# A change to a kernel

A Trainium2 kernel in Tile for eight cores. Each change is traced through the code before it is run; then its result is given, and at the end why.

## The inputs

From the reference program:

~~~python
D_MODEL = 1024
BATCH = 1
SEQ = 512
DEPTH = 1
CHUNK = 64
EPS = 1e-6
GMLP_BLOCK = 128
GMLP_GROUPS = 4
GMLP_GROUP_DIM = 128
GMLP_WIDTH = GMLP_GROUPS * GMLP_GROUP_DIM
HG_HEADS = 8
HG_DK = 128
HG_DV = D_MODEL // HG_HEADS
HG_WIDTH = HG_HEADS * HG_DK
HG_VWIDTH = HG_HEADS * HG_DV
N_BRANCH = 2
D_FF = 4 * D_MODEL
IN_SPLITS = (GMLP_WIDTH, GMLP_WIDTH, HG_WIDTH, HG_WIDTH, HG_VWIDTH, HG_VWIDTH, D_MODEL, D_MODEL)
IN_COLS = sum(IN_SPLITS)
DEPTH_2 = 2
N_A = DEPTH_2 // 2
N_B = DEPTH_2 - N_A
N_HEADS = 16
HEAD_DIM = D_MODEL // N_HEADS
CONV_W = 3
D_FF_2 = 2816
Q_BLOCK = 128
_drawn_inputs = setup_float32
def setup_float32(seed=0):
    out = dict(first_inputs(seed))
    for name, value in second_inputs(seed + 1).items():
        if name != "x":
            out[name + "_2"] = value
    return out
def setup_float32(seed=0):
    import zlib
    import numpy as np
    out = dict(_drawn_inputs(seed))
    spreads = {}
    factors = {'gmlp_ln_g': 3.265,
     'gmlp_ln_b': 8.0,
     'gmlp_bs': 2.757,
     'hg_norm_g': 2.942,
     'attn_norm_2': 3.383,
     'ffn_norm_2': 5.384,
     'kv_norm_2': 28.985,
     'k_norm_2': 31.997,
     'q_norm_2': 27.439}
    for name, (base, spread) in spreads.items():
        noise = np.random.default_rng([zlib.crc32(name.encode()), seed]).standard_normal(out[name].shape)
        drawn = base * np.exp(spread * noise) if base else spread * noise
        out[name] = __import__('jax').numpy.asarray(drawn.astype(out[name].dtype))
    for name, factor in factors.items():
        out[name] = (out[name] * factor).astype(out[name].dtype)
    return out
def setup_inputs():
    return {k: jnp.asarray(v).astype(jnp.bfloat16) for k, v in setup_float32(0).items()}
~~~

## The kernel

This version passes the check below. Parts that the changes do not touch are left out, as marked.

~~~python
import concourse.bass as bass
from concourse import mybir
F32 = mybir.dt.float32
F16 = mybir.dt.float16
BF = mybir.dt.bfloat16
ACT = mybir.ActivationFunctionType
OP = mybir.AluOpType
AX = mybir.AxisListType
RG = [list(range(8))]
ALL8 = ("core_a", "core_b", "hbm")
EPS = 1e-6
def input_shard_spec():
# ... lines 13 to 39 left out
class Seg:
    def __init__(self, i, t0, W, prev):
        self.i, self.t0, self.W, self.prev = i, t0, W, prev
        self.NT, self.NC = W // 128, W // 32
        self.tiles = range(t0 // 128, (t0 + W) // 128)
class Kern:
    def __init__(self, tc, ins, out, es):
        self.tc, self.nc, self.ins, self.out, self.es = tc, tc.nc, ins, out, es
# ... lines 48 to 67 left out
    def ps(self, shape, dt=F32):
        return self.pp.tile(list(shape), dt, name="ps_%d" % self.id(), tag="ps", bufs=7)
    def warm(self, n):
        for _ in range(n):
            self.mm(self.wps[:], self.wrow[:, 0:128], self.wrow[:], True, True)
    def mm(self, out, lhsT, rhs, start, stop):
        return self.nc.tensor.matmul(out, lhsT, rhs, start=start, stop=stop)
    def kmm(self, out, wfn, rfn, n):
        for j in range(n):
            self.mm(out, wfn(j), rfn(j), j == 0, j == n - 1)
    def act(self, out, in_, f, **kw):
        return self.nc.scalar.activation(out, in_, f, **kw)
    def tt(self, out, a, b, op, eng=None):
        return (eng or self.nc.vector).tensor_tensor(out, a, b, op)
    def stt(self, out, in0, s, in1, op0, op1):
        return self.nc.vector.scalar_tensor_tensor(out, in0, s, in1, op0, op1)
    def ts(self, out, in0, s1, op0, s2=None, op1=OP.bypass, eng=None):
        return (eng or self.nc.vector).tensor_scalar(out, in0, s1, s2, op0, op1)
# ... lines 86 to 88 left out
    def block(self, stream="b", ag=0, st=(), agm=0):
        self.unblock()
        q = self.q = {"ag": [self.agt([128, 8, 256], F16, "ag") for _ in range(ag)],
                      "stag": [self.agt([128, 8, n], F32, "stag") for n in st],
                      "agm": [self.agt([64, 8, 512], F16, "agm") for _ in range(agm)]}
        outs = [t[:] for v in q.values() for t in v]
# ... lines 95 to 105 left out
    def gather(self, src, tag="ag"):
        o = self.q[tag].pop(0)
        self.xch(o[:], src, repeat="R p f -> S p R f")
        return o
    def a2a(self, src):
        o = self.q["ag"].pop(0)
        self.xch(o[:], src, rearrange="R p S f -> S p R f")
        return o
    def later(self, src, shape, name, parts=None):
        t = self.wp.tile(shape, BF, name=name)
        for dst, sr in (parts(t) if parts else [(t[:], src)]):
            self.pending.append((t, dst, sr))
# ... lines 118 to 129 left out
    def consts(self):
# ... lines 131 to 144 left out
        self.idb = cp.tile([128, 128], BF, name="idb")
        nc.vector.tensor_copy(self.idb[:], self.idf[:])
        self.idh = cp.tile([128, 128], F16, name="idh")
        nc.vector.tensor_copy(self.idh[:], self.idf[:])
        self.wps = self.pp.tile([128, 512], F32, name="wps", tag="warm", bufs=1)
# ... lines 150 to 152 left out
        self.ts(self.id32[:], self.idf[:], 32.0, OP.mult)
# ... lines 154 to 157 left out
    def consts2(self):
# ... lines 159 to 161 left out
        for r in range(4):
            s = slice(32 * r, 32 * r + 32)
# ... lines 164 to 168 left out
        self.cmask = cp.tile([128, 128], BF, name="cmask")
        nc.gpsimd.memset(self.cmask[:], 0.0)
        nc.gpsimd.affine_select(out=self.cmask[:], in_=self.cmask[:], compare_op=OP.is_ge, fill=-1e30, base=0,
# ... lines 172 to 176 left out
    def loads(self):
        nc, ins = self.nc, self.ins
# ... lines 179 to 182 left out
        for t in range(4):
            self.x4.append(self.load(ins["x"][0, 128 * t:128 * t + 128, :], [128, 1024], "x4_%d" % t, b1))
# ... lines 185 to 238 left out
        self.ffw(0)
    def load_g(self):
        p = self.ps((128, 8), BF)
        self.nc.tensor.transpose(p[:], self.gm8[:], self.idb[0:8, 0:8])
        self.g_mix = self.cp.tile([128, 8], F32, name="g_mix")
        self.act(self.g_mix[:], p[:], ACT.Copy)
    def loads1p(self):
        nc = self.nc
        self.vp = self.ps((128, 64 + 128), BF)
        nc.tensor.transpose(self.vp[:, 0:64], self.vr[:], self.idb[0:64, 0:64])
        nc.tensor.transpose(self.vp[:, 64:192], self.ws[:], self.idb[:])
    def loads1(self):
        nc, b1, p = self.nc, self.ap_, self.vp
        vc = self.cp.tile([128, 64], F32, name="vcol")
        nc.vector.tensor_copy(vc[:], p[:, 0:64])
        c = lambda i, n=128: vc[0:n, i:i + 1]
        self.g_hg, self.g_ffn, self.g_fin = c(0), c(1), c(2)
        self.g_f = [c(4), c(5)]
        self.cv_a = [c(6 + i) for i in range(3)]
        self.cv_f = [[[c(9 + 6 * m + 3 * l + i) for i in range(3)] for m in range(3)] for l in range(2)]
        self.g_kvo, self.g_q1o = c(27), c(28)
        self.kn_c = c(44)
        self.qn_c = self.cp.tile([128, 1], F32, name="qn_c")
        self.ts(self.qn_c[:], c(45), 0.125, OP.mult)
        self.g_ffn_h = self.cp.tile([128, 1], F32, name="g_ffn_h")
        self.ts(self.g_ffn_h[:], c(1), 0.5, OP.mult)
        self.g_ffn_h = self.g_ffn_h[:]
        self.gfa = self.cp.tile([128, 1], F32, name="gfa")
        self.tt(self.gfa[:], c(2), c(3), OP.mult)
        self.wsT = b1.tile([128, 128], BF, name="wsT")
        nc.vector.tensor_copy(self.wsT[:], p[:, 64:192])
        nc.vector.memset(self.wsT[64:128, 0:64], 0.0)
        self.ln_g = c(46, 64)
        self.ln_b = c(47, 64)
    def std(self, n, K, cols, pool=None):
        return self.load(self.ins[n][0].rearrange("(j p) n -> p j n", p=128), [128, K // 128, cols], "w_" + n, pool)
    def ffw(self, l):
        nc, pid = self.nc, self.pid
        fu, fd = self.ins["ffn_w_up_2"], self.ins["ffn_w_down_2"]
        self.wup.append([self.later(fu[l, :, bass.ds(pid * 352 + 2816 * i, 352)].rearrange("(j p) n -> p j n", p=128), [128, 8, 352], "wup%d%d" % (l, i)) for i in range(2)])
        self.wdn.append(self.later(None, [128, 3, 1024], "wdn%d" % l, lambda t: [
            (t[:, 0:2, :], fd[l, 0:256, :].rearrange("(j p) n -> p j n", p=128)), (t[0:96, 2, :], fd[l, 256:352, :])]))
    def loads2(self):
        nc, ins, pid = self.nc, self.ins, self.pid
        kv, qg = ins["w_kvf_2"], ins["b_w_qg_2"]
        ld = lambda src, n, c: self.later(src[:, bass.ds(pid * 128 + c, 128)].rearrange("(j p) n -> p j n", p=128), [128, 8, 128], n)
        raw = {"k": ld(kv, "wk", 0)}
        raw["v"] = self.later(None, [128, 8, 130], "wv", lambda t: [
            (t[:, :, 0:128], kv[:, bass.ds(pid * 128 + 1024, 128)].rearrange("(j p) n -> p j n", p=128)),
            (t[:, :, 128:130], kv[:, bass.ds(pid * 2 + 2048, 2)].rearrange("(j p) n -> p j n", p=128))])
        raw.update({"q": ld(qg[0], "wq", 0), "g": ld(qg[0], "wg", 1024)})
        self.wbout = self.later(ins["b_w_out_2"][0].rearrange("(j p) n -> p j n", p=128), [128, 8, 128], "wbout")
        self.ffw(1)
        self.fw = raw
    def rpow(self, ss, add, w, act=False):
        r, t = self.r([128, w], F32, "rs_r"), self.r([128, w], F32, "rs_t")
        if act:
            self.act(t[:], ss, ACT.Ln, bias=self.addc[add][:])
            self.act(r[:], t[:], ACT.Exp, scale=-0.5)
        else:
            self.ts(t[:], ss, add, OP.add)
            self.nc.gpsimd.tensor_tensor(r[:], t[:], self.nhalf[:, 0:w], OP.pow)
        return r
    def diag(self, s, r4):
        dg = self.r([128, s.NT, 128], F32R, "diag")
        self.tt(dg[:], self.idf[:].unsqueeze(1).to_broadcast([128, s.NT, 128]), r4.unsqueeze(2).to_broadcast([128, s.NT, 128]), OP.mult)
        return dg
    def spread(self, s, dg):
        p = self.ps((128, s.W))
        self.mm(p[:], self.c32[:], dg[:].rearrange("p a b -> p (a b)"), True, True)
        return p
    def rb1(self, s, act=False):
        s.r4 = self.rpow(self.sums(s)[:], 1024 * EPS, s.NT, act)
    def rb2(self, s):
        s.dg = self.diag(s, s.r4[:])
    def rb3(self, s):
# ... lines 315 to 325 stand in the diff
        yield
        xn = self.xt(s)
        def hsend(k):
            h = self.r([128, s.W], F16, "hsend")
            self.stt(h[:], p[:], g[k], s.xg[k][:], OP.mult, OP.add)
            return h[:]
        h0 = hsend(0)
        pre()
        s.h = self.gather(h0)
        if half:
            self.stt(xn[:], p[:], 0.5, s.x[:], OP.mult, OP.add)
        else:
            self.tt(xn[:], p[:], s.x[:], OP.add)
        s.x = xn
        sqs = []
        for sc in (None,) + tuple(more):
            sq = self.r([128, s.W], BF, "sq")
            self.act(sq[:], xn[:], ACT.Square, **({} if sc is None else {"scale": sc}))
            sqs.append(sq)
        yield
        if len(g) > 1 and s.prev:
            h1 = hsend(1)
        n = len(sqs)
        pst = self.ps((128, s.NT * n))
        for i, sq in enumerate(sqs):
            for t in range(s.NT):
                self.mm(pst[:, s.NT * i + t:s.NT * i + t + 1], sq[:, 128 * t:128 * t + 128], self.onesb[:, 0:1], True, True)
        st = self.r([128, s.NT * n], F32, "st_own")
        self.act(st[:], pst[:], ACT.Copy)
        s.ss = self.gather(st[:], "stag")
        if len(g) > 1:
            yield
            s.hq = self.gather(h1 if s.prev else hsend(1))
    def sends(self, A, B, warm1, warm2, warm3, *args, **kw):
        a, b = self.send(A, *args, **kw), self.send(B, *args, **kw)
        next(a)
        next(a)
        self.warm(warm1)
        next(b)
        next(a, None)
        next(b)
        self.warm(warm2)
        next(b, None)
        self.warm(warm3)
    def wmm(self, w, src):
        def mm(s):
            p, rhs = self.ps((128, s.W)), src(s)
            self.kmm(p[:], lambda j: w[:, j, :], lambda j: rhs[:, j, :], 8)
            return p
        return mm
    def sums(self, s):
        ss = self.r([128, s.ss.shape[2]], F32, "st_sum")
        self.nc.vector.tensor_reduce(ss[:], s.ss[:].rearrange("p r t -> p t r"), axis=AX.X, op=OP.add)
        return ss
    def rs(self, s):
        p = self.ps((128, s.W))
        self.kmm(p[:], lambda j: self.idh[:], lambda j: s.o[:, j, :], 8)
        return p
    def b1_in(self, s):
        nc = self.nc
        s.ss1 = self.r([128, s.NT], F32, "ss1")
        for k, t in enumerate(s.tiles):
            junk = self.r([128, 1024], BF, "junk")
            if k == 0:
                self.act(junk[:], self.x4[t][:], ACT.Square, accum_out=s.ss1[:, k:k + 1])
            else:
                nc.vector.tensor_tensor_reduce(junk[:], self.x4[t][:], self.x4[t][:], 1.0, 0.0, OP.mult, OP.add, s.ss1[:, k:k + 1])
    def b1_r1(self, s):
        s.r1 = self.rpow(s.ss1[:], 1024 * EPS, s.NT, True)
    def b1_dh(self, s):
        r1 = s.r1
        dh = s.dh = self.r([128, s.NT, 2, 128], BF, "dh")
        for k in range(s.NT):
            self.ts(dh[:, k, 0, :], self.id32[:], r1[:, k:k + 1], OP.mult)
            self.stt(dh[:, k, 1, :], self.id32[:], r1[:, k:k + 1], dh[:, k, 0, :], OP.mult, OP.subtract)
    def b1_hT(self, s, js):
        dh = s.dh
        if js[0] == 0:
            s.hT = self.a(s, [128, 8, s.W], F16, "hT")
        hT = s.hT
        for j in js:
            p = self.ps((128, s.W))
            for k, t in enumerate(s.tiles):
                for q in range(2):
                    self.mm(p[:, 128 * k:128 * k + 128], self.x4[t][:, 128 * j:128 * j + 128], dh[:, k, q, :], q == 0, q == 1)
            if j % 2 or j == 0:
                self.act(hT[:, j, :], p[:], ACT.Copy, scale=self.g_mix[:, j:j + 1])
            else:
                self.ts(hT[:, j, :], p[:], self.g_mix[:, j:j + 1], OP.mult)
# ... lines 415 to 418 left out
    def tproj(self, s, w, n):
        o = self.ps((128, s.NT, n))
        for t in range(s.NT):
            for j in range(8):
                self.mm(o[:, t, :], s.hT[:, j, 128 * t:128 * t + 128], w[:, j, :], j == 0, j == 7)
# ... lines 424 to 426 left out
    def zf_ev(self, s):
        s.zfc = self.a(s, [128, s.W], F32, "zfc")
        self.ts(s.zfc[:], s.zf[:], -40.0, OP.max)
# ... lines 430 to 432 left out
    def hg_C(self, s):
        C = s.C = self.a(s, [128, s.W], F32, "C")
        init = s.prev.C[:, s.prev.W - 1:s.prev.W] if s.prev else 0.0
        self.nc.vector.tensor_tensor_scan(C[:], self.onerow[:, 0:s.W], s.L[:], init, OP.mult, OP.add)
        s.C3 = self.v3(C)
        s.zl = self.r([128, s.W], F32, "zl")
        self.tt(s.zl[:], s.zfc[:], s.L[:], OP.add, self.nc.gpsimd)
    def hg_t(self, s):
        W, C3 = s.W, s.C3
        t1 = s.t1 = self.a(s, [128, W], F32, "hg1")
        self.tt(self.v3(t1), C3[:, :, 15:16].to_broadcast([128, s.NC, 32]), C3, OP.subtract)
        kx = self.r([128, W], F32, "kx")
        self.tt(kx[:], t1[:], s.zl[:], OP.add)
        s.kt0 = self.r([128, W], F32, "kt0")
        self.act(s.kt0[:], kx[:], ACT.Exp, scale=-1.0)
    def hg_v(self, s):
        s.v = self.a(s, [128, s.NT, 128], F32R, "v")
        self.act(s.v[:], s.zi[:], ACT.Copy)
    def hg_k(self, s):
        s.kt = self.a(s, [128, s.W], F32, "kt")
        self.ts(s.kt[:], s.kt0[:], 1e18, OP.min)
    def hg_d(self, s):
        NC, C3 = s.NC, s.C3
        dm = self.r([128, NC], F32, "dm")
        if s.prev:
            self.tt(dm[:, 0:1], s.prev.C3[:, s.prev.NC - 1, 15:16], C3[:, 0, 15:16], OP.subtract)
        else:
            self.nc.vector.memset(dm[:, 0:1], 0.0)
        self.tt(dm[:, 1:NC], C3[:, 0:NC - 1, 15], C3[:, 1:NC, 15], OP.subtract)
# ... lines 462 to 467 left out
    def zq_ev(self, s):
        s.zqc = self.a(s, [128, s.W], F32, "zqc")
        self.ts(s.zqc[:], s.zq[:], -40.0, OP.max)
    def hg_Lq(self, s):
        s.Lq = self.softplus_neg(s, s.zqc[:], "Lq")
    def hg_t1q(self, s):
        s.t1q = self.r([128, s.W], F32, "hg1q")
        self.tt(s.t1q[:], s.t1[:], s.Lq[:], OP.subtract)
# ... lines 476 to 481 left out
    def hg_qh(self, s):
        s.qh = self.a(s, [128, s.W], F32R, "qh")
        self.tt(self.v3(s.qh), self.v3(s.qt), s.dd[:].unsqueeze(2).to_broadcast([128, s.NC, 32]), OP.mult, self.nc.gpsimd)
    def zuv_mm(self, s):
        if not s.prev:
# ... lines 487 to 493 left out
    def b1_tanh(self, s):
        s.tg = self.a(s, [128, 2, s.W], F32, "tg")
        self.act(s.tg[:], s.gp[:], ACT.Tanh, scale=0.5)
# ... lines 497 to 500 left out
    def zo_ev(self, s, k):
        zoc = self.a(s, [128, s.W], F32, "zoc")
        self.ts(zoc[:], self.zo[:, k, :], -40.0, OP.max)
        s.zoc = zoc[:]
    def b1_x(self, s):
        p = self.ps((128, s.W), BF)
        for k, t in enumerate(s.tiles):
            self.nc.tensor.transpose(p[:, 128 * k:128 * k + 128], self.xown[:, t, :], self.idb[:])
        s.x = self.xt(s)
        self.act(s.x[:], p[:], ACT.Copy)
    def softplus_neg(self, s, z, name):
        e = self.r([128, s.W], F32, "spe")
        self.act(e[:], z, ACT.Exp, scale=-1.0)
# ... lines 514 to 518 left out
    def hg_kT(self, s):
# ... lines 520 to 524 left out
        self.act(s.kT[:], kTp[:], ACT.Copy)
    def hg_kv(self, s):
        NT, kT, v = s.NT, s.kT, s.v
        s.kvp = [self.ps((128, NT, 128)) for _ in range(4)]
        for t in range(NT):
            for r in range(4):
                q = slice(32 * r, 32 * r + 32)
                self.mm(s.kvp[r][:, t, :], kT[q, 128 * t:128 * t + 128], v[q, t, :], True, True)
    def hg_score(self, s):
        NT, kt, qt = s.NT, s.kt, s.qt
        s.A = self.ps((128, NT, 32))
        for c in range(s.NC):
            t, r = c // 4, c % 4
            self.mm(s.A[32 * r:32 * r + 32, t, :], kt[:, 32 * c:32 * c + 32], qt[:, 32 * c:32 * c + 32], True, True)
        s.Abd = self.a(s, [128, NT, 128], F32R, "Abd")
        self.nc.gpsimd.memset(s.Abd[:].bitcast(F32), 0.0)
    def hg_mask(self, s, r):
        q = slice(32 * r, 32 * r + 32)
        self.tt(s.Abd[q, :, q], s.A[q, :, :], self.tri[q, :].unsqueeze(1).to_broadcast([32, s.NT, 32]), OP.mult)
    def hg_state(self, s, c):
# ... lines 545 to 548 left out
        s.last = (lambda c: s.prev.T[:, s.prev.NC - 1, :] if c == 0 else T[:, c - 1, :])
        t, r = c // 4, c % 4
        if c == 0 and not s.prev:
            self.nc.vector.tensor_copy(T[:, 0, :], kvp[0][:, 0, :])
        else:
            self.stt(T[:, c, :], s.last(c), dd[:, c:c + 1], kvp[r][:, t, :], OP.mult, OP.add)
# ... lines 555 to 561 left out
    def hg_out(self, s):
# ... lines 563 to 565 left out
        for t in range(NT):
            self.mm(op_[:, 128 * t:128 * t + 128], v[:, t, :], Abd[:, t, :], True, False)
            for r in range(4):
                c = 4 * t + r
                if c or s.prev:
                    self.mm(op_[:, 32 * c:32 * c + 32], last(c), s.qh[:, 32 * c:32 * c + 32], False, r == 3)
        yield
        osq = self.r([128, W], BF, "sq")
        self.act(osq[:], op_[:], ACT.Square)
# ... lines 575 to 578 left out
        self.mm(oss[:], self.onesb[:], osq[:], True, True)
        yield
        lo = self.r([128, W], F32, "lo")
        self.act(lo[:], oss[:], ACT.Ln, scale=1.0 / 128, bias=self.epsc[:])
        yield
        ea = self.r([128, W], F32, "ea")
        self.stt(ea[:], lo[:], 0.5, s.Lo[:], OP.mult, OP.add)
        eb = self.r([128, W], F32, "eb")
        self.act(eb[:], ea[:], ACT.Exp, scale=-1.0)
        yield
        of = self.r([128, W], F16, "of")
        self.tt(of[:], og[:], eb[:], OP.mult)
        s.oag = self.gather(of[:])
    def gmlp_gelu(self):
# ... lines 593 to 595 left out
        self.act(self.gsq[64:128, :], self.zg[64:128, :].bitcast(F32), ACT.Square)
    def gmlp(self):
        nc, zg = self.nc, self.zg
        p = self.ps((128, 4, 66))
        sq = self.ps((128, 4))
        for t in range(4):
            q = slice(128 * t, 128 * t + 128)
            self.mm(p[:, t, :], zg[64:128, q], self.iz[64:128, :], True, True)
            self.mm(sq[:, t:t + 1], self.gsq[64:128, q], self.onesb[64:128, 0:1], True, True)
        st = self.r([128, 8], F32, "lnst")
        self.act(st[:, 4:8], sq[:], ACT.Copy)
        self.act(st[:, 0:4], p[:, :, 64], ACT.Copy)
# ... lines 608 to 610 left out
    def gmlp_gv(self):
        self.gv = self.ap_.tile([128, 4, 64], F32, name="gv")
        self.act(self.gv[:], self.gvp[:, :, 0:64], ACT.Copy)
    def gmlpD(self):
        rsp = self.ps((64, 128))
        self.mm(rsp[:], self.onesb[:, 0:64], self.wsT[:], True, True)
        self.lnD = self.ap_.tile([64, 128], F32, name="lnD")
        self.stt(self.lnD[:], rsp[:], self.ln_b, self.bsrow[:], OP.mult, OP.add)
    def gmlp2(self):
        nc, NT, gv = self.nc, 4, self.gv
        ln = self.r([128, 2 * NT], F32, "lnsum")
        nc.vector.tensor_reduce(ln[:], self.stg[:].rearrange("p r s -> p s r"), axis=AX.X, op=OP.add)
        mu = self.r([128, NT], F32, "mu")
        self.ts(mu[:], ln[:, 0:NT], 1.0 / 512, OP.mult)
        m2 = self.r([128, NT], F32, "m2")
        self.tt(m2[:], mu[:], mu[:], OP.mult)
# ... lines 627 to 629 left out
    def gmlp3(self):
        nc, NT, gv, mu, rl = self.nc, 4, self.gv, self.mu, self.rl
        n1 = self.r([128, NT, 64], F16, "n1")
        for t in range(NT):
            self.ts(n1[:, t, :], gv[:, t, :], mu[:, t:t + 1], OP.subtract, rl[:, t:t + 1], OP.mult)
        self.n1 = n1
    def gmlp4(self):
        NT, n1 = 4, self.n1
        mx = self.ps((64, 512))
        for t in range(NT):
            self.mm(mx[:, 128 * t:128 * t + 128], n1[:, t, :], self.wsT[:], True, True)
        mb = self.r([64, 512], F32, "mb")
        self.stt(mb[:].rearrange("p (t q) -> p t q", t=NT), mx[:].rearrange("p (t q) -> p t q", t=NT), self.ln_g,
                 self.lnD[:].unsqueeze(1).to_broadcast([64, NT, 128]), OP.mult, OP.add)
        gm = self.r([64, 512], F16, "gm")
        self.tt(gm[:], mb[:], self.zg[0:64, :].bitcast(F32), OP.mult)
        self.gmag = self.gather(gm[:], "agm")
    def b1_yb(self, s):
# ... lines 648 to 650 left out
        self.stt(s.mb2[:], s.tg[:, 1, :], 1.0, yb[:], OP.add, OP.mult)
    def b1_ya(self, s):
# ... lines 653 to 656 left out
        self.stt(ma[:], s.tg[:, 0, :], 1.0, ya[:], OP.add, OP.mult)
        mix = self.r([128, W], F16, "mix")
        self.tt(mix[:], ma[:], s.mb2[:], OP.add)
        if not s.prev:
            self.block(ag=4, st=[2, 2])
        s.mag = self.gather(mix[:])
    def evac(self, i, out, in_):
        if i % 2:
            self.act(out, in_, ACT.Copy)
        else:
            self.nc.vector.tensor_copy(out, in_)
    def ff1(self, s, ms):
        s.ffp = getattr(s, "ffp", [])
        for m in ms:
            p = self.ps((128, s.W))
            s.ffp.append(p)
            self.kmm(p[:], lambda j: self.wff1[:, j, 128 * m:128 * m + 128], lambda j: s.h[:, j, :], 8)
    def ff1_act(self, s):
        W = s.W
        s.ffa = a = self.a(s, [128, 4, W], F16, "ffact")
        for m in range(4):
            z = self.r([128, W], F32, "ffz")
            self.stt(z[:], s.ffp[m][:], 0.0, s.rb[:], OP.max, OP.mult)
            self.act(a[:, m, :], z[:], ACT.Square)
    def ff_pair(self, A, B):
        self.ff1(A, (0, 1))
        self.rb1(A)
        self.rb2(A)
        self.rb3(A)
# ... lines 686 to 689 left out
        self.rb2(B)
        self.rb3(B)
        self.ff1(B, (1, 2, 3))
        self.ff1_act(B)
    def ff2(self, s, mid={}):
        W, a = s.W, s.ffa
        parts = self.r2(s, [128, 8, W], F16, "parts")
        for d in range(8):
# ... lines 698 to 700 left out
            self.evac(d, parts[:, d, :], p[:])
        mid.get(8, int)()
        if not s.prev:
# ... lines 704 to 709 left out
    def l0_rr1(self, s):
# ... lines 711 to 713 left out
        self.stt(t[:], ss[:, 0:NT], EPS, ss[:, NT:2 * NT], OP.mult, OP.add)
# ... lines 715 to 717 left out
    def l0_rr3(self, s):
        p = self.spread(s, s.dg)
        s.rr2, s.rr = self.r([128, s.W], F32, "rr2"), self.r([128, s.W], F32, "rr")
        self.act(s.rr2[:], p[:], ACT.Square)
        self.act(s.rr[:], p[:], ACT.Copy)
    def l0_ch0(self, s, p1, p2):
        cs = self.r([128, s.W], F32, "cs")
        self.act(cs[:], p1[:], ACT.Copy)
        s.ch0 = self.r([128, s.W], F32, "ch0")
        self.tt(s.ch0[:], p2[:], cs[:], OP.mult)
    def l0_u1(self, s):
        W = s.W
        ch = s.ch = self.a(s, [128, 2 + W], F32, "ch")
        self.halo(s, ch[:, 0:2], s.prev and s.prev.ch[:, s.prev.W:s.prev.W + 2])
        self.tt(ch[:, 2:2 + W], s.ch0[:], s.rr2[:], OP.mult)
        s.cv0 = self.r([128, W], F32, "cv0")
        self.act(s.cv0[:], ch[:, 2:2 + W], ACT.Copy, scale=self.cv_a[2])
    def l0_bs(self, s, p0):
        s.bs = self.r([128, s.W], F32, "bs_")
        self.tt(s.bs[:], p0[:], s.rr[:], OP.mult)
    def l0_u2(self, s):
        W, ch, taps = s.W, s.ch, self.cv_a
        t1 = self.r([128, W], F32, "cv1")
        self.stt(t1[:], ch[:, 1:1 + W], taps[1], s.cv0[:], OP.mult, OP.add)
        cvo = self.r([128, W], F32, "cvo")
        self.stt(cvo[:], ch[:, 0:W], taps[0], t1[:], OP.mult, OP.add)
        s.u = self.r([128, W], F16, "uu")
        self.tt(s.u[:], cvo[:], s.bs[:], OP.mult)
    def l0_ug(self, s):
        if not s.prev:
# ... lines 748 to 758 left out
    def l0(self, A, B, sent):
# ... lines 760 to 766 left out
        next(sent)
        a0 = self.l0_mm(A, 0)
        self.l0_u1(A)
        next(sent)
        self.l0_bs(A, a0)
        self.l0_x1(A)
        next(sent, None)
# ... lines 774 to 782 left out
        self.scaled_x(A, self.g_f[0])
        mk = lambda s: self.send(s, self.wmm(self.waout, lambda s: s.uag), False, [self.g_f[0]])
        a, b = mk(A), mk(B)
        self.l0_rr3(B)
        next(a)
        self.l0_u1(B)
        b0 = self.l0_mm(B, 0)
        next(a)
        self.l0_bs(B, b0)
        next(a, None)
        self.l0_u2(B)
        self.l0_ug(B)
        self.warm(4)
        A.up = [self.up(A, 0, 0, 0)]
# ... lines 797 to 799 left out
        self.scaled_x(B, self.g_f[0])
        self.rb2(A)
        A.up.append(self.up(A, 0, 0, 1))
        next(b)
        self.rb3(A)
        next(b)
        A.up.append(self.up(A, 0, 0, 2))
        A.ag = [self.up(A, 0, 1, 0)]
        next(b, None)
    def halo(self, s, dst, src):
        if s.prev:
# ... lines 811 to 820 left out
    def ffn_am(self, s, m, p):
        W, n = s.W, self.FN[m]
        if m == 0:
            s.am = self.r2(s, [128, 3, 2 + W], F32, "am")
            for q, k in ((slice(0, 2), 128), (2, 96)):
                self.halo(s, s.am[0:k, q, 0:2], s.prev and s.prev.am[0:k, q, s.prev.W:s.prev.W + 2])
            s.cv = [self.r([128, W], F32, "cv%d" % k) for k in range(6)]
        self.tt(s.am[0:n, m, 2:2 + W], p[:], s.rb[0:n, :], OP.mult)
    def ffn_c1(self, s, l, m):
        n = self.FN[m]
        self.act(s.cv[m][0:n, :], s.am[0:n, m, 2:2 + s.W], ACT.Copy, scale=self.cv_f[l][m][2][0:n, :])
    def ffn_c2(self, s, l, m):
        W, am, cv, n, taps = s.W, s.am, s.cv, self.FN[m], self.cv_f[l][m]
        self.stt(cv[3 + m][0:n, :], am[0:n, m, 1:1 + W], taps[1][0:n, :], cv[m][0:n, :], OP.mult, OP.add)
        self.stt(cv[m][0:n, :], am[0:n, m, 0:W], taps[0][0:n, :], cv[3 + m][0:n, :], OP.mult, OP.add)
        self.act(cv[3 + m][0:n, :], cv[m][0:n, :], ACT.Silu)
        self.tt(cv[m][0:n, :], cv[3 + m][0:n, :], s.rb[0:n, :], OP.mult, self.nc.gpsimd)
    def ffn_gate(self, s, l, pg):
        W, cv = s.W, s.cv
        s.g = g = self.a(s, [128, 3, W], F16, "ffg%d" % l)
        for m, n in enumerate(self.FN):
            self.tt(g[0:n, m, :], pg[m][:], cv[m][0:n, :], OP.mult)
    def ffn_send(self, A, B, l, b):
        A.up = [self.up(A, l, 0, 0)]
        self.rb1(A)
        self.rb2(A)
        A.up += [self.up(A, l, 0, 1), self.up(A, l, 0, 2)]
        self.rb3(A)
        next(b)
        next(b)
        A.ag = [self.up(A, l, 1, 0)]
        next(b, None)
    def ffn_pair(self, A, B, l):
# ... lines 854 to 867 left out
        b.append(up(B, l, 0, 1))
        self.rb2(B)
        self.rb3(B)
        self.ffn_c2(A, l, 2)
        b.append(up(B, l, 0, 2))
        ag.append(up(A, l, 1, 2))
# ... lines 874 to 878 left out
        self.ffn_gate(A, l, ag)
        if l:
            self.xtoks(A)
        c1, c2 = [lambda m=m: self.ffn_c2(B, l, m) for m in (1, 2)]
        if l:
            self.down_last(A, 0)
            c1()
            self.down_last(A, 1)
            c2()
        else:
            self.down(A, 0, {2: c1, 4: c2}, (1, 1, 0, 1, 1, 0, 1, 0))
        bg += [up(B, l, 1, 1), up(B, l, 1, 2)]
        if l:
            self.xtoks(B)
        self.ffn_gate(B, l, bg)
    def down(self, s, l, mid={}, ev=(0, 1) * 4):
        W, g = s.W, s.g
        parts = self.r2(s, [128, 8, W], F16, "parts")
        dn = self.wdn[l]
        for d in range(8):
            mid.get(d, int)()
            p = self.ps((128, W))
            for m in range(3):
                n = 128 if m < 2 else 96
                self.mm(p[:], dn[0:n, m, 128 * d:128 * d + 128], g[0:n, m, :], m == 0, m == 2)
            self.evac(ev[d], parts[:, d, :], p[:])
        s.o = self.a2a(parts[:])
    def l1_tiles(self):
        A = self.ap_.tile
        self.nb = A([128, 2, 512], F32, name="nb")
        self.upto = A([128, 384], F32R, name="upto")
        u = self.upto[:].bitcast(F32)
        self.nc.gpsimd.memset(u[:, 0:128], 0.0)
        self.nc.gpsimd.memset(u[:, 128:384], 1.0)
        self.nc.gpsimd.affine_select(out=u[:, 128:256], in_=u[:, 128:256], compare_op=OP.is_ge, fill=0.0, base=0,
                                     pattern=[[1, 128]], channel_multiplier=-1)
        self.ones2 = A([128, 256], F32R, name="ones2")
        self.nc.gpsimd.memset(self.ones2[:].bitcast(F32), 1.0)
        self.kn = A([128, 512], F16, name="kn")
        self.vs = A([128, 4, 128], F16, name="vs")
    def l1_mm(self, s, nm, o):
        h = s.hq if nm in "qg" else s.h
        self.kmm(o, lambda j: self.fw[nm][:, j, :], lambda j: h[:, j, :], 8)
    def l1_km(self, s):
        s.pkq = [self.ps((128, s.W))]
        self.l1_mm(s, "k", s.pkq[0][:])
    def l1_qm(self, s):
        s.pkq.append(self.ps((128, s.W)))
        self.l1_mm(s, "q", s.pkq[1][:])
    def l1_vm(self, s):
        s.vp = self.ps((128, s.NT, 130))
        for t in range(s.NT):
            for j in range(8):
                self.mm(s.vp[:, t, :], s.h[:, j, 128 * t:128 * t + 128], self.fw["v"][:, j, :], j == 0, j == 7)
    def l1_gm(self, s):
        s.pg = self.ps((128, s.W))
        self.l1_mm(s, "g", s.pg[:])
    def l1_f(self, s):
        NT = s.NT
        fz, fb, fc, fe = [self.r([128, NT, 2], F32, "fz%d" % i) for i in range(4)]
        self.stt(fz[:], s.vp[:, :, 128:130], 32.0, s.r4[:].unsqueeze(2).to_broadcast([128, NT, 2]), OP.mult, OP.mult)
        self.tt(fb[:], fz[:], self.bfr[:].unsqueeze(1).to_broadcast([128, NT, 2]), OP.add)
        self.ts(fc[:], fb[:], -40.0, OP.max)
        self.act(fe[:], fc[:], ACT.Exp, scale=-1.0)
        s.fl = self.a(s, [128, NT, 2], F32R, "fl")
        self.act(s.fl[:], fe[:], ACT.Ln, bias=1.0)
    def l1_nbm(self, s):
        p = s.nbp = self.ps((128, 2, s.W))
        for hd in range(2):
            ts = [(s.fl[:, 0, hd:hd + 1], self.upto[:, 128:384]), (s.fl[:, 1, hd:hd + 1], self.upto[:, 0:256])]
            if s.prev:
                ts.append((s.prev.fs[:, hd:hd + 1], self.ones2[:]))
            for k, (f, u) in enumerate(ts):
                self.mm(p[:, hd, :], f.to_broadcast([128, 128]), u, k == 0, k == len(ts) - 1)
    def l1_nb(self, s):
# ... lines 954 to 964 stand in the diff
        s.pn.append(self.ps((128, s.W)))
        self.mm(s.pn[i][:], self.blk[:], s.sqz[i][:], True, True)
    def l1_e(self, s, i):
# ... lines 968 to 974 stand in the diff
        else:
            s.qn = self.a(s, [128, s.W], F16, "qn")
            self.stt(s.qn[:], s.z[1][:], self.qn_c[:], s.e[1][:], OP.mult, OP.mult)
    def l1_v(self, s):
        if not s.prev:
            s.fs = self.a(s, [128, 2], F32R, "fs")
            self.tt(s.fs[:], s.fl[:, 0, :], s.fl[:, 1, :], OP.add)
        NT = s.NT
        self.stt(self.vs[:, s.t0 // 128:s.t0 // 128 + NT, :], s.vp[:, :, 0:128], 32.0, s.r4[:].unsqueeze(2).to_broadcast([128, NT, 128]), OP.mult, OP.mult)
    def l1_g1(self, s):
        W = s.W
        gs = self.r([128, W], F32, "gs")
        self.tt(gs[:], s.pg[:], s.rb[:], OP.mult)
        s.gc = self.r([128, W], F32, "gc")
        self.ts(s.gc[:], gs[:], -40.0, OP.max)
    def l1_g2(self, s):
        W = s.W
        ge = self.r([128, W], F32, "ge")
        self.act(ge[:], s.gc[:], ACT.Exp, scale=-1.0)
        gl = self.r([128, W], F32, "gl")
        self.act(gl[:], ge[:], ACT.Ln, bias=1.0)
        s.sg = self.a(s, [128, W], F32, "sg")
        self.act(s.sg[:], gl[:], ACT.Exp, scale=-1.0)
    def l1_sm(self, s, ks=(0, 1)):
# ... lines 999 to 1009 stand in the diff
        n = 128 * (i + 1)
        if hd == 0:
            s.rsum = self.r([128, 2], F32, "sR")
# ... lines 1013 to 1019 stand in the diff
        self.act(P[:, 0:n], sc[:, 0:n], ACT.Exp, bias=nm[:], accum_out=s.rsum[:, hd:hd + 1])
        s.P.append(P)
        if hd == 1:
            s.sm = getattr(s, "sm", []) + [(s.P, s.rsum)]
    def l1_n(self, s, k):
        n = 128 * (s.tiles[k] + 1)
# ... lines 1026 to 1039 stand in the diff
            s.oT = self.r([128, s.W], F16, "oT")
# ... lines 1041 to 1047 stand in the diff
        for hd in range(2):
            hs = slice(64 * hd, 64 * hd + 64)
            for j in range(i + 1):
                self.mm(ot[hs, :], self.vs[:, j, hs], PT[hd][:, 128 * j:128 * j + 128], j == 0, j == i)
        self.tt(s.oT[:, q], s.sg[:, q], ot[:], OP.mult)
    def l1_send(self, s):
        if not s.prev:
            self.block(ag=4, st=[2, 2])
        s.oag = self.gather(s.oT[:])
    def l1_pair(self, A, B, b):
        self.l1_km(A)
        self.rb1(A)
        self.rb2(A)
        self.l1_vm(A)
        self.rb3(A)
        next(b)
        self.l1_z(A, 0)
        self.l1_f(A)
        next(b)
        self.l1_blk(A, 0)
        self.l1_qm(A)
        self.l1_nbm(A)
        next(b)
        self.l1_e(A, 0)
        self.l1_v(A)
        next(b, None)
        self.l1_z(A, 1)
        self.l1_gm(A)
# ... lines 1076 to 1136 stand in the diff
        for t in range(s.NT):
            self.nc.tensor.transpose(xp[:, 128 * t:128 * t + 128], s.x[:, 128 * t:128 * t + 128], self.idf[:])
        s.xtok = self.xt(s)
        self.act(s.xtok[:], xp[:], ACT.Copy)
    def down_last(self, s, t):
        g, dn = s.g, self.wdn[1]
        if t == 0:
            s.pl = self.r2(s, [128, 2, 8, 128], F16, "parts")
        parts = s.pl[:, t]
        for hf in range(2):
            p = self.ps((128, 512))
            for m in range(3):
                n = 128 if m < 2 else 96
                self.mm(p[:], g[0:n, m, 128 * t:128 * t + 128], dn[0:n, m, 512 * hf:512 * hf + 512], m == 0, m == 2)
            self.evac(hf, parts[:, 4 * hf:4 * hf + 4, :], p[:].rearrange("p (d c) -> p d c", d=4))
        self.xch(s.ol[:, t], parts, rearrange="R p S f -> S p R f")
    def fin1(self, s, t):
        p = self.ps((128, 128))
        self.kmm(p[:], lambda j: self.idh[:], lambda j: s.ol[:, t, j, :], 8)
        o = self.r([128, 128], BF, "fin")
        self.tt(o[:], p[:], s.xtok[:, 128 * t:128 * t + 128], OP.add)
        self.xch(s.gs[t][:], o[:], repeat="R p f -> S p R f")
    def last_tiles(self, *segs):
        outs = []
        for s in segs:
            s.ol = self.agt([128, 2, 8, 128], F16, "ag")
            s.gs = [self.agt([128, 8, 128], BF, "fin") for _ in range(s.NT)]
            outs += [s.ol[:]] + [g[:] for g in s.gs]
        self.unblock()
        self.bes, self.ncc = self.ES(), 0
        self.cc = self.bes.enter_context(self.tc.collective(replica_groups=RG, shared_outs=outs, sems=8, stream="b"))
    def fin2(self, s):
        for k, t in enumerate(s.tiles):
            (self.nc.scalar if k and s.prev else self.nc.sync).dma_start(
                self.out[0, 128 * t:128 * t + 128, :], s.gs[k][:].rearrange("p r c -> p (r c)"))
    def build(self, ExitStack):
        self.ES, self.bes = ExitStack, None
        segs = []
        for i, (t0, W) in enumerate(SEGS):
            segs.append(Seg(i, t0, W, segs[-1] if segs else None))
        def each(*fs):
            for f in fs:
                for s in segs:
                    f(s)
        with self.tc.manual_schedule():
            self.table("natural_log_exp_and_others")
            self.consts()
            self.warm(7)
            with self.tc.tile_pool(name="b1", bufs=1, reuse_waits="tile") as self.ap_:
                self.loads()
                A, B = segs
                self.all = Seg(9, 0, 512, None)
                self.b1_in(A)
                self.load_g()
                self.warm(9)
                self.b1_r1(A)
                self.b1_dh(A)
                self.b1_in(B)
                self.b1_hT(A, range(2))
                self.b1_r1(B)
                self.b1_hT(A, range(2, 8))
                self.zf_mm(A)
                self.zf_ev(A)
                self.zi_mm(A)
                self.b1_dh(B)
                self.hg_C(A)
                self.b1_hT(B, range(5))
                self.hg_t(A)
                self.b1_hT(B, range(5, 8))
                self.zq_mm(A)
                self.zf_mm(B)
                self.hg_k(A)
                self.hg_v(A)
                self.zq_ev(A)
                self.hg_kT(A)
                self.zi_mm(B)
# ... lines 1213 to 1231 left out
                nA, nB = (lambda: next(hA, None)), (lambda: next(hB, None))
# ... lines 1233 to 1244 left out
                self.act(eB[:], B.zoc, ACT.Exp, scale=-1.0)
# ... lines 1246 to 1268 left out
                for s in segs:
                    self.scaled_x(s, self.g_ffn)
                self.b1_ya(A)
                self.b1_ya(B)
                self.warm(5)
# ... lines 1274 to 1282 left out
            for s in segs:
                self.scaled_x(s, self.gfa[:])
            self.ff2(A)
            a, b = [self.send(s, self.rs, False, [self.gfa[:]], more=[self.g_fin]) for s in segs]
            n = lambda g, k=1: (lambda: [next(g, None) for _ in range(k)])
            self.ff2(B, {5: n(a, 2), 8: n(a)})
            self.warm(2)
            self.l0(A, B, b)
            self.ffn_pair(A, B, 0)
            for s in segs:
                self.scaled_x(s, self.g_kvo, self.g_q1o)
            a, b = [self.send(s, self.rs, False, [self.g_kvo, self.g_q1o], pre=lambda s=s: self.block(ag=2 if s.prev else 3, st=[2])) for s in segs]
            self.down(B, 0, {0: n(a, 2), 4: n(a)})
            next(a, None)
            next(a, None)
# ... lines 1298 to 1305 left out
            self.warm(1)
# ... lines 1307 to 1310 left out
~~~

## The check

Each version is built for the chip and then run in the instruction-level simulator with its race detector on. The run must end, and the outputs must be finite and agree with the reference within bounds. A version can fail by a data race, a semaphore race, a deadlock, NaN or inf, wrong values, a read of memory that it has not written, or a refusal by the build. The simulator fills memory that was never written with NaN and refuses most reads of bytes that still belong to an earlier tile. Tile gives a tile its slot at its first write; tiles of one tag take their slots in the order in which the code first writes them, while other ready work may be reordered; a deadlock over slots is found when the kernel is built.

## Change 1, to the kernel above

~~~diff
--- before.py
+++ after.py
@@ -315,11 +315,14 @@
         p = self.spread(s, s.dg)
         s.rb = self.r([128, s.W], F32, "rbc")
         self.act(s.rb[:], p[:], ACT.Copy)
-    def scaled_x(self, s, *gs):
+    def scaled_x(self, s, *gs, eng=None):
         s.xg = []
         for g in gs:
             xg = self.r([128, s.W], F32, "xg")
-            self.act(xg[:], s.x[:], ACT.Copy, scale=g)
+            if eng:
+                self.ts(xg[:], s.x[:], g, OP.mult, eng=eng)
+            else:
+                self.act(xg[:], s.x[:], ACT.Copy, scale=g)
             s.xg.append(xg)
     def send(self, s, mm, half, g, more=(), pre=int):
         p = mm(s)
@@ -954,11 +957,14 @@
         self.act(self.nb[:, :, s.t0:s.t0 + s.W], s.nbp[:], ACT.Copy)
     def l1_z(self, s, i):
         if i == 0:
-            s.z, s.sqz, s.e, s.pn = [], [], [], []
+            s.z, s.sqz, s.e, s.pn = [], [], {}, []
         z = self.r([128, s.W], F32, "zkq")
         self.tt(z[:], s.pkq[i][:], s.rb[:], OP.mult)
         sq = self.r([128, s.W], BF, "sqz")
-        self.act(sq[:], z[:], ACT.Square)
+        if s.prev:
+            self.tt(sq[:], z[:], z[:], OP.mult, None if i else self.nc.gpsimd)
+        else:
+            self.act(sq[:], z[:], ACT.Square)
         s.z.append(z)
         s.sqz.append(sq)
     def l1_blk(self, s, i):
@@ -968,7 +974,7 @@
         l, e = self.r([128, s.W], F32, "hn_l"), self.r([128, s.W], F32, "hn_e")
         self.act(l[:], s.pn[i][:], ACT.Ln, scale=1.0 / 64, bias=self.epsc[:])
         self.act(e[:], l[:], ACT.Exp, scale=-0.5)
-        s.e.append(e)
+        s.e[i] = e
     def l1_kq(self, s, i):
         if i == 0:
             self.stt(self.kn[:, s.t0:s.t0 + s.W], s.z[0][:], self.kn_c, s.e[0][:], OP.mult, OP.mult)
@@ -999,11 +1005,12 @@
         s.S = getattr(s, "S", {})
         for k in ks:
             i = s.tiles[k]
+            n = 128 * (i + 1)
+            both = None if s.prev else self.ps((128, 2, n))
             for hd in range(2):
                 hs = slice(64 * hd, 64 * hd + 64)
-                n = 128 * (i + 1)
-                S = s.S[k, hd] = self.ps((128, n))
-                self.mm(S[:], s.qn[hs, 128 * k:128 * k + 128], self.kn[hs, 0:n], True, False)
+                S = s.S[k, hd] = self.ps((128, n))[:] if s.prev else both[:, hd, :]
+                self.mm(S, s.qn[hs, 128 * k:128 * k + 128], self.kn[hs, 0:n], True, False)
                 self.mm(S[:, 128 * i:n], self.idb[:], self.cmask[:], False, True)
     def l1_s(self, s, k, hd):
         nc, i, S = self.nc, s.tiles[k], s.S[k, hd]
@@ -1013,7 +1020,7 @@
             s.P = []
         sc = self.r([128, 512], F32, "sS")
         m = self.r([128, 1], F32, "sM")
-        nc.vector.tensor_tensor_reduce(sc[:, 0:n], S[:], self.nb[:, hd, 0:n], 1.0, -3e38, OP.add, OP.max, m[:])
+        nc.vector.tensor_tensor_reduce(sc[:, 0:n], S, self.nb[:, hd, 0:n], 1.0, -3e38, OP.add, OP.max, m[:])
         nm = self.r([128, 1], F32, "sN")
         self.ts(nm[:], m[:], -1.0, OP.mult)
         P = self.r([128, 512], F16, "sP")
@@ -1026,14 +1033,13 @@
         P, rsum = s.sm[k]
         ri = self.r([128, 2], F32, "sI")
         self.nc.vector.reciprocal(ri[:], rsum[:])
-        s.tp = getattr(s, "tp", []) + [[]]
+        tp = self.ps((128, 2, n), F16)
+        s.tp = getattr(s, "tp", []) + [tp]
         for hd in range(2):
             Pn = self.r([128, 512], F16, "sPn")
             self.ts(Pn[:, 0:n], P[hd][:, 0:n], ri[:, hd:hd + 1], OP.mult)
-            tp = self.ps((128, n), F16)
             for j in range(s.tiles[k] + 1):
-                self.nc.tensor.transpose(tp[:, 128 * j:128 * j + 128], Pn[:, 128 * j:128 * j + 128], self.idh[:])
-            s.tp[k].append(tp)
+                self.nc.tensor.transpose(tp[:, hd, 128 * j:128 * j + 128], Pn[:, 128 * j:128 * j + 128], self.idh[:])
     def l1_o(self, s, k, ev):
         i = s.tiles[k]
         if k == 0:
@@ -1041,7 +1047,7 @@
         PT = []
         for hd in range(2):
             t = self.r([128, 512], F16, "sPT")
-            self.evac(ev[hd], t[:, 0:128 * (i + 1)], s.tp[k][hd][:])
+            self.evac(ev[hd], t[:, 0:128 * (i + 1)], s.tp[k][:, hd, :])
             PT.append(t)
         q = slice(128 * k, 128 * k + 128)
         ot = self.ps((128, 128))
@@ -1076,61 +1082,61 @@
         self.l1_kq(A, 0)
         self.l1_blk(A, 1)
         self.l1_e(A, 1)
-        self.l1_nb(A)
         self.l1_g1(A)
         self.l1_km(B)
-        self.l1_kq(A, 1)
         self.rb1(B, True)
         self.pump(9)
-        self.l1_sm(A)
+        self.l1_kq(A, 1)
+        self.l1_qm(B)
+        self.l1_nb(A)
+        self.rb2(B)
+        self.rb3(B)
         self.l1_g2(A)
-        self.rb2(B)
+        self.l1_vm(B)
+        self.l1_z(B, 0)
+        self.l1_z(B, 1)
+        self.l1_sm(A, (0,))
+        self.l1_f(B)
+        self.l1_blk(B, 0)
+        self.l1_blk(B, 1)
+        self.l1_sm(A, (1,))
         self.l1_s(A, 0, 0)
-        self.rb3(B)
+        self.l1_e(B, 1)
+        self.l1_e(B, 0)
+        self.l1_v(B)
+        self.l1_nbm(B)
+        self.l1_nb(B)
         self.l1_s(A, 0, 1)
-        self.l1_qm(B)
-        self.l1_z(B, 0)
-        self.l1_blk(B, 0)
         self.l1_s(A, 1, 0)
+        self.l1_kq(B, 1)
+        self.l1_kq(B, 0)
+        self.l1_gm(B)
         self.l1_s(A, 1, 1)
-        self.l1_vm(B)
-        self.l1_z(B, 1)
         self.l1_n(A, 0)
-        self.l1_e(B, 0)
-        self.l1_blk(B, 1)
-        self.l1_f(B)
+        self.l1_sm(B)
+        self.l1_s(B, 0, 0)
         self.l1_n(A, 1)
-        self.l1_e(B, 1)
-        self.l1_v(B)
-        self.l1_kq(B, 0)
-        self.l1_nbm(B)
-        self.l1_o(A, 0, (1, 0))
-        self.l1_kq(B, 1)
-        self.l1_nb(B)
+        self.l1_s(B, 0, 1)
+        self.l1_g1(B)
+        self.l1_o(A, 0, (0, 0))
+        self.l1_s(B, 1, 0)
         self.l1_o(A, 1, (1, 0))
         self.l1_send(A)
-        self.l1_sm(B)
-        self.l1_gm(B)
-        self.scaled_x(A, self.g_f[1])
-        self.l1_s(B, 0, 0)
-        self.l1_s(B, 0, 1)
-        self.l1_g1(B)
+        self.scaled_x(A, self.g_f[1], eng=self.nc.gpsimd)
+        self.l1_s(B, 1, 1)
+        self.l1_n(B, 0)
         self.l1_g2(B)
-        self.l1_s(B, 1, 0)
+        self.scaled_x(B, self.g_f[1], eng=self.nc.gpsimd)
         mk = lambda s: self.send(s, self.wmm(self.wbout, lambda s: s.oag), False, [self.g_f[1]])
         a, b = mk(A), mk(B)
+        self.l1_o(B, 0, (1, 0))
         next(a)
-        self.l1_s(B, 1, 1)
-        self.l1_n(B, 0)
+        self.l1_n(B, 1)
         next(a)
-        self.warm(2)
-        self.l1_n(B, 1)
-        self.l1_o(B, 0, (1, 0))
-        next(a, None)
         self.l1_o(B, 1, (1, 0))
         self.l1_send(B)
         self.table("silu_and_others")
-        self.scaled_x(B, self.g_f[1])
+        next(a, None)
         self.ffn_send(A, B, 1, b)
     def xtoks(self, s):
         xp = self.ps((128, s.W))
~~~

### Trace

1. The diff, hunk by hunk.
   - `scaled_x` gains `eng`; with it, `xg` is written by a tensor_scalar instead of an ACT Copy.
   - `l1_z`: `s.e` becomes a dict. For B the square `sqz` moves to GpSimd (i=0) or VectorE (i=1).
   - `l1_e` stores by index.
   - `l1_sm`/`l1_s`: for A, both heads' scores share one PSUM tile `(128, 2, n)`; `S` becomes an access pattern.
   - `l1_n`/`l1_o`: both heads' transposes share one F16 tile `(128, 2, n)`.
   - `l1_pair`: order changes for B's projections, scores, softmax and sends; `warm(2)` goes.

2. `scaled_x` on GpSimd. Reads `s.x` and `g_f[1]` = `c(5)`, a column of the SBUF tile `vcol`; writes SBUF `xg`. No PSUM operand, so the Trainium skill's ban on GpSimd in PSUM is not met. Each Q7 core reads and writes its own partitions. `s.x` of B was set in the previous `send`, second stage, before this point. Only two "xg" tiles are live, where `scaled_x(s, self.g_kvo, self.g_q1o)` over both segments already holds four. Closes.

3. `l1_z` for B. `self.tt(sq[:], z[:], z[:], OP.mult, ...)`: both inputs are the same F32 SBUF tile, hence one quadrant, with BF output in SBUF. For i=0 `None if i else self.nc.gpsimd` gives GpSimd; for i=1, VectorE. `z` is written by VectorE and read by GpSimd; Tile generates that wait. Legal.

4. Does the dict break an index? A runs `l1_e(A, 0)`, `l1_e(A, 1)`; B runs `l1_e(B, 1)`, then `l1_e(B, 0)`. `s.pn` is a list appended by `l1_blk(B, 0)` then `l1_blk(B, 1)`, both before either `l1_e`. `l1_kq` reads `s.e[0]` or `s.e[1]`, each written earlier. `s.z` is appended 0 then 1. `s.e[i] = e` closes it.

5. Shared score tile of A. Tiles i=0 and i=1 give n=128 and 256; 2 x 256 x 4 = 2048 bytes, exactly one bank. B has n=384 and 512 and keeps one tile per head. Head 0 issues start=True over columns 0..n, then the mask matmul with stop=True. Only then does head 1 issue start=True, which clears the bank's bits but no data. Head 0's group is already closed and gets no further matmul, so its sums stay. Values hold.

6. Question: do the two heads collide as different row tiles in one bank? Head 0 contracts partitions 0..63 and head 1 partitions 64..127. The skill's PSUM page warns that two TensorE writes from different row tiles into one bank may collide. The order on the engine is rows 0..63; `self.mm(S[:, 128 * i:n], self.idb[:], self.cmask[:], False, True)` on all 128 rows; rows 64..127; all 128 rows. The TensorE page says matmuls start and complete in program order, and the overlap is between disjoint row groups. The full-row matmul shares rows with both neighbours, so head 1 streams behind it and it behind head 0. The two half-array matmuls are never adjacent. The pair (64 rows, then 128 rows) in one bank was already there; the new adjacency (128 rows, then 64 rows) also shares rows. The remaining risk is a checker that treats the two halves pairwise.

7. Transpose tile. The largest n is 512: 2 x 512 x 2 bytes = 2048, one bank. Each transpose writes 128 F16 elements at unit step from an even, 4-byte-aligned start, so every pair is an aligned word. F16 transposes never accumulate, so cleared bits do not matter. `s.tp[k]` is appended in k order for A and B alike.

8. Question: `self.evac(ev[hd], ...)` with `(1, 0)` makes ACT read head 0 and VectorE read head 1 of one bank, which the PSUM page calls a collision even for two reads. These are two engines on one Tile tensor; Tile's bank tracking serializes any same-bank pair of engines within a tensor. `l1_o(A, 0, (0, 0))` uses VectorE alone. It costs time, not correctness.

9. PSUM slots, 7 under tag "ps", from `l1_pair`'s entry. First writes: 1 kA, 2 vpA, 3 spread A, 4 p of b, 5 pnA0, 6 qA, 7 nbpA, 8 pst, 9 pgA, 10 pnA1, 11 kB, 12 qB, 13 spread B, 14 vpB, 15 SA0, 16 pnB0, 17 pnB1, 18 SA1, 19 nbpB, 20 pgB, 21 tpA0, 22 to 25 the four SB, 26 tpA1, 27 and 28 ot of A, 29 tpB0, 30 ot of B, 31 p of a, 32 tpB1, 33 ot of B.

10. Live counts. At 12: nbpA, kB, qB = 3. At 18: vpB, SA0, pnB0, pnB1, SA1 = 5. At 25: pgB, tpA0, four SB = 6. `l1_s(B, 0, 0)` frees one, then 26 makes 6 again. Never 8. Strict rotation also holds: 14 needs nbpA, read by `l1_nb(A)` before `l1_vm(B)`; 22 needs SA0, finished by `l1_s(A, 0, 1)`; 25 needs SA1, finished by `l1_s(A, 1, 1)`; 27 needs pgB, read by `l1_g1(B)` just before `l1_o(A, 0, ...)`; 32 needs SB11, finished by `l1_s(B, 1, 1)`.

11. SBUF rotation. "sP": A's four live, `l1_n(A, 0)` frees two before B's first; the peak stays 4. "sR" peaks at 2 as before. "zkq" stays at 2. "hn_e" was already 2 for B. "sqz" rises from 1 to 2 for B, since `l1_z(B, 1)` now precedes `l1_blk(B, 0)`. Its buffer count is in the lines left out. Even with one slot, VectorE would wait for TensorE's `l1_blk(B, 0)`, which needs only `sqz` 0, an already free bank and TensorE work whose inputs come earlier. No runtime cycle appears; what the builder does with that case is not shown.

12. Producers before readers after the reorder. `l1_qm(B)` reads `B.hq`, gathered by `next(b, None)`. `l1_sm(A, (0,))` follows `l1_kq(A, 0)` and `l1_kq(A, 1)`. `l1_s(A, 0, 0)` follows `l1_nb(A)`. `l1_sm(B)` follows both `l1_kq(B, ...)`; `l1_s(B, 0, 0)` follows `l1_nb(B)`. `l1_o(B, 0, ...)` follows `l1_g2(B)` and `l1_v(B)`. `l1_nbm(B)` uses `A.fs` from `l1_v(A)`. All written first.

13. Exchanges. `l1_send(A)` opens the block with 4 "ag" and 2 "stag". Pops: A.oag, A.h at the second `next(a)`, B.oag, A's stag, then B.h and B's stag. Counts match, and every core runs the same order. `next(a, None)` now follows `self.table("silu_and_others")`, but its only ACT function is Copy, present in every set; Exp and Ln of `l1_g2(B)` come earlier.

14. Weighing. No certain fault was found. The riskiest new access is the two heads' score matmuls from different row halves into one bank; the full-row mask matmul between them closes it. Second is the "sqz" pair, whose buffer count is unseen. The forecast is a pass.

Verdict before the run: it passes the check (chance of passing: 80 in 100).

### Result

The version failed with a data race.

~~~text
concourse.bass_interp.WorkerRaceCondition: Worker process crashed during simulation: 1 (exit code 1), 2 (exit code 1), 3 (exit code 1), 4 (exit code 1), 5 (exit code 1), 6 (exit code 1), 7 (exit code 1), 8 (exit code 1)
Worker 1 raised bass_rust.PsumBankConflict: PSUM bank conflict (core 0): PE WRITE(ps_398_2035) and the earlier PE WRITE(ps_398_2035) both use PSUM bank 2, partitions 0-31, and nothing orders them: the earlier instruction is PE instruction #1577 and engine PE is only synchronized with PE instructions through #1510. PSUM collision: two Tensor Engine matmuls from different row tiles (stationary operands at SBUF partitions 0 and 64, tiling mode 64x128) write the same PSUM bank quadrant (partitions 0-127 and 0-127) without ordering. The PE array runs different row tiles of one tiling mode concurren [cut]
Prior Instruction I-2036 :  PE Matmult out=[dt.float32@ps_398_2035_set:[[256, 128], [1, 128]]] in=[dt.float16@kn_983_set:[[512, 64], [1, 128]], dt.float16@qn_0_1986_set:[[256, 64], [1, 128]]] start_tensor_calc=True stop_tensor_calc=False tile_size=(64, 128) tile_position=(0, 0) ldweights=False  layer=timed_kernel
Current Instruction I-2038 :  PE Matmult out=[dt.float32@ps_398_2035_set+128:[[256, 128], [1, 128]]] in=[dt.float16@kn_983_set+32768:[[512, 64], [1, 128]], dt.float16@qn_0_1986_set+16384:[[256, 64], [1, 128]]] start_tensor_calc=True stop_tensor_calc=False tile_size=(64, 128) tile_position=(64, 0) ldweights=False  layer=timed_kernel
Prior Instruction Traceback:
File "kernel.py", line 39, in kernel
Kern(tc, ins, outs[0], es).build(ExitStack)
File "kernel.py", line 1305, in build
self.l1_pair(A, B, b)
File "kernel.py", line 1098, in l1_pair
self.l1_sm(A, (0,))
~~~

## Why change 1 failed

Another version passed the same check. Against the failing version (the hunks that bear on the fault; 5 others are left out):

~~~diff
--- before.py
+++ after.py
@@ -1002,16 +1002,24 @@
         s.sg = self.a(s, [128, W], F32, "sg")
         self.act(s.sg[:], gl[:], ACT.Exp, scale=-1.0)
     def l1_sm(self, s, ks=(0, 1)):
+        if not s.prev and len(ks) > 1:
+            for k in ks:
+                self.l1_sm(s, (k,))
+            return
         s.S = getattr(s, "S", {})
         for k in ks:
             i = s.tiles[k]
             n = 128 * (i + 1)
-            both = None if s.prev else self.ps((128, 2, n))
             for hd in range(2):
                 hs = slice(64 * hd, 64 * hd + 64)
-                S = s.S[k, hd] = self.ps((128, n))[:] if s.prev else both[:, hd, :]
+                if s.prev or not k:
+                    s.S[hd] = self.ps((128, n if s.prev else 384))
+                S = s.S[k, hd] = s.S[hd][:, 0:n] if s.prev or not k else s.S[hd][:, 128:384]
                 self.mm(S, s.qn[hs, 128 * k:128 * k + 128], self.kn[hs, 0:n], True, False)
-                self.mm(S[:, 128 * i:n], self.idb[:], self.cmask[:], False, True)
+        for k in ks:
+            for hd in range(2):
+                i = s.tiles[k]
+                self.mm(s.S[k, hd][:, 128 * i:128 * i + 128], self.idb[:], self.cmask[:], False, True)
     def l1_s(self, s, k, hd):
         nc, i, S = self.nc, s.tiles[k], s.S[k, hd]
         n = 128 * (i + 1)
~~~

The fault is in `l1_sm`. `both = None if s.prev else self.ps((128, 2, n))` puts A's two heads into one PSUM tile. In the call `self.l1_sm(A, (0,))`, n is 128, so head 0 writes columns 0 to 127 and head 1 columns 128 to 255 of one bank.

Head 0 contracts partitions 0 to 63 (I-2036, tile position (0, 0)) and head 1 partitions 64 to 127 (I-2038, tile position (64, 0)). Both are 64x128 tiles, and both write all 128 output partitions.

The rule is in the message and on the PSUM page: two row tiles of one tiling mode may not write one bank quadrant unordered. Tile adds only queue order between TensorE instructions. The detector counts PE as synchronized only through #1510, before #1577, so the mask matmul issued between the heads orders nothing for it.

In the repair, `s.S[hd] = self.ps((128, n if s.prev else 384))` gives each head its own bank. A's two k share it, always from the same row half. That cures the fault, because no PSUM tile then receives score matmuls from both row halves.

Chip harm is unclear: the PSUM page measured colliding row tiles, but the case with a full-row matmul between them was not run.

The trace in hindsight. Step 6 went wrong. It found the exact pair and cited the PSUM warning, then closed it with "The full-row matmul shares rows with both neighbours, so head 1 streams behind it and it behind head 0." That was an inference from program order on the TensorE page. The PSUM page leaves that synchronization to software.

The step also named a checker that treats the halves pairwise as the remaining risk, and step 14 still called it closed.

The printed code was enough. `hs = slice(64 * hd, 64 * hd + 64)` with `both[:, hd, :]` puts two row tiles in one bank, where the passing kernel's `S = s.S[k, hd] = self.ps((128, n))` inside the `hd` loop kept one bank per head. The mask matmul stood between the heads there too, so the separate tiles were the protection.

Step 14's second worry, the "sqz" pair, is not what the message reports; the printed hunk does not show whether the passing version keeps that order.

To carry over. When a change packs several matmul outputs into one PSUM bank, compare the start partitions of their stationary operands. Outputs of different row tiles of one tiling mode must not share a bank quadrant without explicit ordering, and a full-row matmul queued between them does not count as ordering for this detector.
